# Start-up load of the vector parameters split over three DMA queues, and an earlier down-bias and residual step at the end of the expert sequence

A Trainium2 kernel in raw Bass, reviewed for correctness before it was run.

## The reference

~~~python
import math
import jax, jax.numpy as jnp
from jax import lax
import numpy as np
D_MODEL = 1024
BATCH = 1
SEQ = 256
DEPTH = 1
N_META = 16
CONV_W = D_MODEL // 2
CONV_GROUPS = 8
LRU_W = D_MODEL // 2
LRU_HEADS = 8
D_MIX = CONV_W + LRU_W
D_IN = 2 * CONV_W + 2 * LRU_W
CONV_K = 31
LRU_CONV_K = 4
RG_C = 8.0
N_EXPERTS = 32
TOP_K = 4
D_EXPERT = D_MODEL
SWIGLU_ALPHA = 1.702
SWIGLU_LIMIT = 7.0
NORM_EPS = 1e-6
LN_EPS = 1e-5
kernel_name = "hymba_conformer_rglru_moe_block"
def rms_norm(x, g):
    x32 = x.astype(jnp.float32)
    y = x32 * lax.rsqrt(jnp.mean(x32 * x32, axis=-1, keepdims=True) + NORM_EPS)
    return (y * g.astype(jnp.float32)).astype(x.dtype)
def layer_norm(x, g, b):
    x32 = x.astype(jnp.float32)
    mu = jnp.mean(x32, axis=-1, keepdims=True)
    xc = x32 - mu
    y = xc * lax.rsqrt(jnp.mean(xc * xc, axis=-1, keepdims=True) + LN_EPS)
    return (y * g.astype(jnp.float32) + b.astype(jnp.float32)).astype(x.dtype)
def causal_depthwise_conv(x, w, b):
    k = w.shape[0]
    xp = jnp.pad(x, ((0, 0), (k - 1, 0), (0, 0)))
    y = lax.conv_general_dilated(
        xp, w[:, None, :].astype(x.dtype), window_strides=(1,), padding="VALID",
        dimension_numbers=("NWC", "WIO", "NWC"), feature_group_count=x.shape[-1])
    return y + b.astype(x.dtype)
def conformer_conv_group(val, gate, dw_w, dw_b, ln_g, ln_b):
    u = val * jax.nn.sigmoid(gate)
    u = causal_depthwise_conv(u, dw_w, dw_b)
    u = layer_norm(u, ln_g, ln_b)
    return jax.nn.silu(u)
def _lru_combine(left, right):
    a1, b1 = left
    a2, b2 = right
    return a1 * a2, a2 * b1 + b2
def rg_lru(x, w_a, b_a, w_x, b_x, lam):
    bsz, t, c = x.shape
    xh = x.reshape(bsz, t, LRU_HEADS, c // LRU_HEADS)
    r = jax.nn.sigmoid(jnp.einsum("bthi,hij->bthj", xh, w_a).reshape(bsz, t, c) + b_a)
    i = jax.nn.sigmoid(jnp.einsum("bthi,hij->bthj", xh, w_x).reshape(bsz, t, c) + b_x)
    r32 = r.astype(jnp.float32)
    log_a = -RG_C * r32 * jax.nn.softplus(-lam.astype(jnp.float32))
    a = jnp.exp(log_a)
    mult = jnp.sqrt(-jnp.expm1(2.0 * log_a))
    is_start = (jnp.arange(t) == 0)[None, :, None]
    mult = jnp.where(is_start, 1.0, mult)
    bterm = mult * (i.astype(jnp.float32) * x.astype(jnp.float32))
    _, h = lax.associative_scan(_lru_combine, (a, bterm), axis=1)
    return h.astype(x.dtype)
def griffin_group(xin, gin, conv_w, conv_b, w_a, b_a, w_x, b_x, lam):
    y = jax.nn.gelu(gin, approximate=True)
    u = causal_depthwise_conv(xin, conv_w, conv_b)
    u = rg_lru(u, w_a, b_a, w_x, b_x, lam)
    return u * y
def moe_ffn(u, w_router, b_router, w_gu, b_gu, w_down, b_down):
    bsz, t, d = u.shape
    tok = u.reshape(bsz * t, d)
    logits = (tok @ w_router + b_router).astype(jnp.float32)
    vals, idx = lax.top_k(logits, TOP_K)
    wts = jax.nn.softmax(vals, axis=-1)
    gates = jnp.einsum("nk,nke->ne", wts, jax.nn.one_hot(idx, N_EXPERTS, dtype=jnp.float32))
    gates = gates.astype(tok.dtype)
    def expert_step(acc, xs):
        wgu, bgu, wd, bd, g = xs
        hgu = tok @ wgu + bgu
        x_glu = jnp.minimum(hgu[:, 0::2], SWIGLU_LIMIT)
        x_lin = jnp.clip(hgu[:, 1::2], -SWIGLU_LIMIT, SWIGLU_LIMIT)
        act = x_glu * jax.nn.sigmoid(SWIGLU_ALPHA * x_glu) * (x_lin + 1.0)
        out = act @ wd + bd
        return acc + g[:, None] * out, None
    acc, _ = lax.scan(expert_step, jnp.zeros_like(tok), (w_gu, b_gu, w_down, b_down, gates.T))
    return acc.reshape(bsz, t, d)
def setup_inputs(seed: int = 0) -> dict:
    key = jax.random.key(seed)
    ks = jax.random.split(key, 24)
    f32 = jnp.float32
    L = DEPTH
    nrm = lambda k, shape, fan_in: jax.random.normal(k, shape, f32) * (fan_in ** -0.5)
    small = lambda k, shape, s=0.02: jax.random.normal(k, shape, f32) * s
    blk = LRU_W // LRU_HEADS
    u = jax.random.uniform(ks[14], (L, LRU_W), f32, 0.9, 0.999)
    a0 = u ** (1.0 / RG_C)
    lam = jnp.log(a0) - jnp.log1p(-a0)
    return {
        "x": jax.random.normal(ks[0], (BATCH, SEQ, D_MODEL), f32),
        "meta_tokens": jax.random.normal(ks[1], (N_META, D_MODEL), f32),
        "g_mix": 1.0 + small(ks[2], (L, D_MODEL)),
        "w_in": nrm(ks[3], (L, D_MODEL, D_IN), D_MODEL),
        "conv_dw_w": nrm(ks[4], (L, CONV_K, CONV_W), CONV_K),
        "conv_dw_b": small(ks[5], (L, CONV_W)),
        "conv_ln_g": 1.0 + small(ks[6], (L, CONV_W)),
        "conv_ln_b": small(ks[7], (L, CONV_W)),
        "lru_conv_w": nrm(ks[8], (L, LRU_CONV_K, LRU_W), LRU_CONV_K),
        "lru_conv_b": small(ks[9], (L, LRU_W)),
        "lru_wa": nrm(ks[10], (L, LRU_HEADS, blk, blk), blk),
        "lru_ba": small(ks[11], (L, LRU_W)),
        "lru_wx": nrm(ks[12], (L, LRU_HEADS, blk, blk), blk),
        "lru_bx": small(ks[13], (L, LRU_W)),
        "lru_lambda": lam,
        "w_out": nrm(ks[15], (L, D_MIX, D_MODEL), D_MIX),
        "g_ffn": 1.0 + small(ks[16], (L, D_MODEL)),
        "w_router": nrm(ks[17], (L, D_MODEL, N_EXPERTS), D_MODEL),
        "b_router": small(ks[18], (L, N_EXPERTS), 0.01),
        "w_gate_up": nrm(ks[19], (L, N_EXPERTS, D_MODEL, 2 * D_EXPERT), D_MODEL),
        "b_gate_up": small(ks[20], (L, N_EXPERTS, 2 * D_EXPERT)),
        "w_down": nrm(ks[21], (L, N_EXPERTS, D_EXPERT, D_MODEL), D_EXPERT),
        "b_down": small(ks[22], (L, N_EXPERTS, D_MODEL)),
        "g_final": 1.0 + small(ks[23], (D_MODEL,)),
    }
def reference(x, meta_tokens, g_mix, w_in, conv_dw_w, conv_dw_b, conv_ln_g, conv_ln_b,
              lru_conv_w, lru_conv_b, lru_wa, lru_ba, lru_wx, lru_bx, lru_lambda, w_out,
              g_ffn, w_router, b_router, w_gate_up, b_gate_up, w_down, b_down, g_final):
    bsz = x.shape[0]
    meta = jnp.broadcast_to(meta_tokens[None].astype(x.dtype), (bsz, N_META, D_MODEL))
    h = jnp.concatenate([meta, x], axis=1)
    for l in range(DEPTH):
        u = rms_norm(h, g_mix[l])
        z = u @ w_in[l]
        c_val, c_gate, r_x, r_gate = jnp.split(
            z, [CONV_W, 2 * CONV_W, 2 * CONV_W + LRU_W], axis=-1)
        conv_out = conformer_conv_group(c_val, c_gate, conv_dw_w[l], conv_dw_b[l],
                                        conv_ln_g[l], conv_ln_b[l])
        lru_out = griffin_group(r_x, r_gate, lru_conv_w[l], lru_conv_b[l], lru_wa[l], lru_ba[l],
                                lru_wx[l], lru_bx[l], lru_lambda[l])
        mix = jnp.concatenate([conv_out, lru_out], axis=-1)
        h = h + mix @ w_out[l]
        u = rms_norm(h, g_ffn[l])
        h = h + moe_ffn(u, w_router[l], b_router[l], w_gate_up[l], b_gate_up[l],
                        w_down[l], b_down[l])
    h = rms_norm(h, g_final)
    return h[:, N_META:]
_drawn_inputs = setup_inputs
def setup_inputs(seed=0):
    import zlib
    import numpy as np
    out = dict(_drawn_inputs(seed))
    spreads = {}
    factors = {'lru_ba': 14.985, 'lru_bx': 10.75, 'b_gate_up': 5.563, 'b_down': 6.398, 'g_final': 8.45}
    for name, (base, spread) in spreads.items():
        noise = np.random.default_rng([zlib.crc32(name.encode()), seed]).standard_normal(out[name].shape)
        drawn = base * np.exp(spread * noise) if base else spread * noise
        out[name] = __import__('jax').numpy.asarray(drawn.astype(out[name].dtype))
    for name, factor in factors.items():
        out[name] = (out[name] * factor).astype(out[name].dtype)
    return out
~~~

## The kernel before

This version passed the check below.

Parts that the change does not touch are left out, as marked.

~~~python
import concourse.bass as bass
from concourse import mybir
from concourse.alu_op_type import AluOpType as ALU
from contextlib import ExitStack
import numpy as np
f32 = mybir.dt.float32
bf16 = mybir.dt.bfloat16
i32 = mybir.dt.int32
ACT = mybir.ActivationFunctionType
AX = mybir.AxisListType
P = 128
D = 1024
KD = D // P
META = 16
SEQ = 256
T = META + SEQ
TT = SEQ // P
CW = 512
CC = CW // P
TAPS = 31
LTAPS = 4
NE = 32
TOPK = 4
F2 = 2 * D
SLOTS = 64
EXTRA = SEQ // SLOTS - 1
CAND = EXTRA * NE
XCOLS = 16
ITEMS = NE + XCOLS
TURN = 10
NEG_EPS, LN_EPS = 1e-6, 1e-5
V_CW, V_CB, V_LG, V_LB, V_LW, V_LCB, V_BA, V_BX, V_LAM = 0, 31, 32, 33, 34, 38, 39, 40, 41
NV = 42
BC = 256
NG = 2 * KD
C_ID, C_ONE, C_TRI, C_SLOT = 0, P, 2 * P, 3 * P
C_TRI96 = 4 * P
C_RR = C_TRI96 + CAND
C_THRB = C_RR + CAND
C_IOTA = C_THRB + P
C_EID = C_IOTA + XCOLS
C_THRC = C_EID + 1
C_COLS = C_THRC + 1
# ... lines 44 to 58 left out
def build(nc, x, meta, g_mix, w_in, cdw, cdb, clg, clb, lcw, lcb, lwa, lba, lwx, lbx, lam,
          w_out, g_ffn, w_router, b_router, w_gu, b_gu, w_dn, b_dn, g_final, const, out):
    ctx = ExitStack()
    with ctx:
        def sb(name, cols, dt=f32):
            return ctx.enter_context(nc.sbuf_tensor(name, [P, cols], dt))
        def sem(name):
            return ctx.enter_context(nc.semaphore(name))
        gu_ring = ctx.enter_context(nc.sbuf_tensor("gu_ring", [P, 2, KD, F2], f32))
        dn_ring = ctx.enter_context(nc.sbuf_tensor("dn_ring", [P, KD, D], f32))
        xh = ctx.enter_context(nc.sbuf_tensor("xh", [P, TT, D], f32))
# ... lines 70 to 75 left out
        stage = ctx.enter_context(nc.sbuf_tensor("stage", [P, 2, BC], f32))
        wr = ctx.enter_context(nc.sbuf_tensor("wr", [P, KD, NE], f32))
# ... lines 78 to 97 left out
        metah = gu_ring[0:META, 1, KD - 1, 0:D]
        vrow = gu_ring[0:NV, 1, KD - 2, 0:CW]
        grow = gu_ring[0:NG, 1, KD - 2, CW:CW + P]
        o = 0
# ... lines 102 to 154 left out
        fx = tiny[:, 36:38]
        sel96 = tiny[0:CAND, 80:80 + XCOLS]
        sel32 = tiny[0:NE, 96:96 + XCOLS]
        postT = stage[0:NE, 0, :]
        gateT = wr[0:NE, :, :].rearrange("p k e -> p (k e)")
        ssq = tiny[:, 0:3]
        rstd = tiny[:, 3:6]
        sp4 = tiny[:, 8:12]
        spt = [tiny[:, 12 + 4 * i:16 + 4 * i] for i in range(4)]
        ssq2, rstd2 = tiny[:, 28:30], tiny[:, 30:32]
        ssq3, rstd3 = tiny[:, 40:44], tiny[:, 44:46]
        gfin = gu_ring[:, 1, 0, 0:D]
        bdn = gu_ring[0:NE, 1, 1, 0:D]
        outb = gu_ring[:, 1, 2, :].rearrange("p (t d) -> p t d", t=TT)
        bank = [ctx.enter_context(nc.psum_tensor(f"bank{i}", [P, 512], f32)) for i in range(8)]
        accb = [[bank[0], bank[1]], [bank[2], bank[3]]]
        gub = [bank[4], bank[5]]
        tb, db = bank[6], bank[7]
        def col(v, c):
            return colv[:, c * NV + v:c * NV + v + 1]
        def gcol(k):
            return colv[:, CC * NV + k:CC * NV + k + 1]
        x_in, meta_in, vec_in, cst_in = sem("x_in"), sem("meta_in"), sem("vec_in"), sem("cst_in")
        vec_in_pool = sem("vec_in_pool")
        lruw_in, route_in = sem("lruw_in"), sem("route_in")
        win_in = [sem(f"win_in{p}") for p in range(KD)]
        wout_in = [sem(f"wout_in{j}") for j in range(4)]
        gu_in = [[sem(f"gu_in{s}_{j}") for j in range(KD)] for s in range(2)]
        dn_in = [sem(f"dn_in{j}") for j in range(4)]
        gu_used = [sem("gu_used0"), sem("gu_used1")]
        dn_used = sem("dn_used")
        wout_used = sem("wout_used")
        dv = sem("dve_step")
        pool_step, bd_zero = sem("pool_step"), sem("bd_zero")
        bias_in = [sem("bias_in0"), sem("bias_in1")]
        vecT, vec_ok = sem("vecT"), sem("vec_ok")
        diag_ok, c3_ps, c3_ok = sem("diag_ok"), sem("c3_ps"), sem("c3_ok")
        rinv0_ok, ms_ok, rt_ok, un_ok = sem("rinv0_ok"), sem("ms_ok"), sem("rt_ok"), sem("un_ok")
        uT_ps, uT_dve, uT_act = sem("uT_ps"), sem("uT_dve"), sem("uT_act")
        z_ps, z_dve, z_act = sem("z_ps"), sem("z_dve"), sem("z_act")
        sp_act, sp_dve = sem("sp_act"), sem("sp_dve")
        lu_ok, lg_ps, lg_act = sem("lu_ok"), sem("lg_ps"), sem("lg_act")
        gelu_ok, sq_ok, rinv_ok = sem("gelu_ok"), sem("sq_ok"), sem("rinv_ok")
        yc_ok, mean_ps, xc_ok, sq2_ok, var_ps = (sem(n) for n in ("yc_ok", "mean_ps", "xc_ok", "sq2_ok", "var_ps"))
        lnv_ok, lns_ok, yn_ok, lsig_ok = sem("lnv_ok"), sem("lns_ok"), sem("yn_ok"), sem("lsig_ok")
        mix_ok, h_ps, h_ok = sem("mix_ok"), sem("h_ps"), sem("h_ok")
        ss2_ok, ms2_ok, rt2_ok = sem("ss2_ok"), sem("ms2_ok"), sem("rt2_ok")
        hT_ps, hT_ok, wr_ok, lg2_ps = sem("hT_ps"), sem("hT_ok"), sem("wr_ok"), sem("lg2_ps")
        lgT_ps, lgT_ok, rinv2_ok, xn_ok = sem("lgT_ps"), sem("lgT_ok"), sem("rinv2_ok"), sem("xn_ok")
        ex_in, ex_ok, mask_ok, pos_ps = sem("ex_in"), sem("ex_ok"), sem("mask_ok"), sem("pos_ps")
        x_dve, x_pe, q_ok = sem("x_dve"), sem("x_pe"), sem("q_ok")
        oh_ok, gath_ps, xg_ok = sem("oh_ok"), sem("gath_ps"), sem("xg_ok")
        glu_ok, gu_read, sg_ok, act_ok = sem("glu_ok"), sem("gu_read"), sem("sg_ok"), sem("act_ok")
        gT_ps, gT_ok, aT_ps, aT_ok = sem("gT_ps"), sem("gT_ok"), sem("aT_ps"), sem("aT_ok")
        y_ps, y_ok, acc_ps = sem("y_ps"), sem("y_ok"), sem("acc_ps")
        tail_in, gfin_in, fin_dve, fin_ss, bd_ps, ms3_ok, rt3_ok, out_ok, out_done = (
            sem(n) for n in ("tail_in", "gfin_in", "fin_dve", "fin_ss", "bd_ps", "ms3_ok", "rt3_ok", "out_ok", "out_done"))
        w_in_v = w_in[0].rearrange("(k p) (b c n) -> p k b c n", p=P, b=4, c=CC)
        w_out_v = w_out[0].rearrange("(k p) n -> p k n", p=P)
        gu_v = w_gu[0].rearrange("e (k p) n -> p e k n", p=P)
        dn_v = w_dn[0].rearrange("e (k p) n -> p e k n", p=P)
        vec_rows = [(V_CW, TAPS, cdw[0]), (V_CB, 1, cdb), (V_LG, 1, clg), (V_LB, 1, clb), (V_LW, LTAPS, lcw[0]),
                    (V_LCB, 1, lcb), (V_BA, 1, lba), (V_BX, 1, lbx), (V_LAM, 1, lam)]
        block = ctx.enter_context(nc.Block())
        @block.sync
        def _(sp):
            for t in range(TT):
                sp.dma_start(xh[:, t, :], x[0, t * P:(t + 1) * P, :]).then_inc(x_in, 16)
            sp.dma_start(cst[:, :], const).then_inc(cst_in, 16)
            for p in range(KD):
                piece = gu_ring[:, 0, p, :].rearrange("p (k b n) -> p k b n", k=KD, b=2)
                for b in range(2):
                    sp.dma_start(piece[:, :, b, :], w_in_v[:, :, 2 * (p // CC) + b, p % CC, :]).then_inc(win_in[p], 16)
            for j in range(4):
                sp.dma_start(dn_ring[:, 2 * j:2 * j + 2, :], w_out_v[:, 2 * j:2 * j + 2, :]).then_inc(wout_in[j], 16)
            def gu_load(s, e, done):
                for j in range(KD):
                    sp.wait_ge(gu_used[s], done * KD + (j + 1))
                    sp.dma_start(gu_ring[:, s, j, :], gu_v[:, e, j, :]).then_inc(gu_in[s][j], 16)
            def dn_load(e, done):
                for j in range(4):
                    if j < 3:
                        sp.wait_ge(dn_used, done * 3 + (j + 1))
                    else:
                        sp.wait_ge(y_ps, done + 1)
                    sp.dma_start(dn_ring[:, 2 * j:2 * j + 2, :], dn_v[:, e, 2 * j:2 * j + 2, :]).then_inc(dn_in[j], 16)
            sp.wait_ge(vecT, 1)
            sp.wait_ge(uT_ps, KD)
            for j in range(KD):
                sp.dma_start(gu_ring[:, 1, j, :], gu_v[:, 0, j, :]).then_inc(gu_in[1][j], 16)
            for j in list(range(4, KD)) + list(range(4)):
                if j >= 4:
                    sp.wait_ge(z_ps, j + 1)
                else:
                    sp.wait_ge(mix_ok, 3)
                    sp.wait_ge(wout_used, 3)
                sp.dma_start(gu_ring[:, 0, j, :], gu_v[:, 1, j, :]).then_inc(gu_in[0][j], 16)
            for j in range(4):
                if j < 3:
                    sp.wait_ge(wout_used, j + 1)
                else:
                    sp.wait_ge(h_ps, 2 * TT)
                sp.dma_start(dn_ring[:, 2 * j:2 * j + 2, :], dn_v[:, 0, 2 * j:2 * j + 2, :]).then_inc(dn_in[j], 16)
            with sp.Fori(1, TURN) as g:
                gu_load(1, g * 2, g - 1)
                dn_load(g * 2 - 1, g * 2 - 2)
                gu_load(0, g * 2 + 1, g - 1)
                dn_load(g * 2, g * 2 - 1)
            gu_load(1, TURN * 2, TURN - 1)
            dn_load(TURN * 2 - 1, TURN * 2 - 2)
            dn_load(TURN * 2, TURN * 2 - 1)
            gu_load(0, TURN * 2 + 1, TURN - 1)
            dn_load(TURN * 2 + 1, TURN * 2)
            with sp.Fori(TURN + 1, NE // 2 - 1) as g:
                gu_load(1, g * 2, g - 1)
                dn_load(g * 2, g * 2 - 1)
                gu_load(0, g * 2 + 1, g - 1)
                dn_load(g * 2 + 1, g * 2)
            gu_load(1, NE - 2, NE // 2 - 2)
            dn_load(NE - 2, NE - 3)
            gu_load(0, NE - 1, NE // 2 - 2)
            sp.wait_ge(gu_used[1], NE // 2 * KD)
            sp.dma_start(bdn, b_dn[0]).then_inc(tail_in, 16)
            sp.dma_start(gfin, g_final.partition_broadcast(P)).then_inc(gfin_in, 16)
            dn_load(NE - 1, NE - 2)
            sp.wait_ge(q_ok, 1)
            n_x = sp.value_load(qi[0:1, XCOLS:XCOLS + 1], min_val=0, max_val=XCOLS - 1)
            with sp.If(n_x > 0):
                with sp.Fori(0, n_x) as q:
                    e = sp.value_load(qi[0:1, bass.ds(q, 1)], min_val=0, max_val=NE - 1)
                    gu_load(0, e, q + (NE // 2 - 1))
                    dn_load(e, q + (NE - 1))
            for t in range(TT):
                for b in range(2):
                    h = slice(512 * b, 512 * b + 512)
                    sp.wait_ge(out_ok, 2 * t + b + 1)
                    sp.dma_start(out[0, t * P:(t + 1) * P, h], outb[:, t, h]).then_inc(out_done, 16)
            sp.wait_ge(out_done, 32 * TT)
        @block.gpsimd
        def _(pool):
            for r, n, src in vec_rows[1::2]:
                pool.dma_start(vrow[r:r + n, :], src).then_inc(vec_in_pool, 16)
            def bias_load(c):
                at = slice(BC * c, BC * c + BC)
                for part in range(3):
                    pool.dma_start(stage[part * NE:(part + 1) * NE, c % 2, :], b_gu[0, :, at]).then_inc(bias_in[c % 2], 16)
            bias_load(0)
            bias_load(1)
            pool.dma_start(wr[:, :, :], w_router[0].rearrange("(k p) e -> p k e", p=P)).then_inc(route_in, 16)
            pool.dma_start(brow, b_router[0].partition_broadcast(P)).then_inc(route_in, 16)
            pool.wait_ge(uT_ps, KD)
            nc.gpsimd.memset(bdiag[:, :, :], 0.0).then_inc(bd_zero, 1)
            pool.wait_ge(bd_zero, 1)
            for w, src in enumerate((lwa, lwx)):
                s4 = src[0].rearrange("(c h) i j -> h i c j", h=2)
                for h in range(2):
                    pool.dma_start(bdiag[64 * h:64 * h + 64, CC * w:CC * (w + 1), 64 * h:64 * h + 64], s4[h]).then_inc(lruw_in, 16)
            steps = 0
            for c in range(F2 // BC):
                at = slice(BC * c, BC * c + BC)
                st = stage[:, c % 2, :]
                pool.wait_ge(bias_in[c % 2], 48 * (c // 2 + 1))
                for part in range(3):
                    for r0 in range(part, 3) if part else (0,):
                        rows_ = slice(r0 * NE, (r0 + 1) * NE) if part else slice(0, CAND)
                        nc.gpsimd.tensor_copy(biasp[rows_, at], st[rows_, :]).then_inc(pool_step, 1)
                        steps += 1
                        pool.wait_ge(pool_step, steps)
                    if part < 2:
                        rows_ = slice(2 * NE, 3 * NE) if part else slice(0, CAND)
                        nc.gpsimd.tensor_tensor(st[rows_, :], st[rows_, :], biasp[rows_, at], ALU.subtract).then_inc(pool_step, 1)
                        steps += 1
                        pool.wait_ge(pool_step, steps)
                if c + 2 < F2 // BC:
                    bias_load(c + 2)
        bias_steps = F2 // BC * 6
        @block.scalar
        def _(act):
            act.dma_start(metah, meta).then_inc(meta_in, 16)
            act.dma_start(grow[0:KD, :], g_mix[0].rearrange("(k n) -> k n", k=KD)).then_inc(vec_in, 16)
            act.dma_start(grow[KD:2 * KD, :], g_ffn[0].rearrange("(k n) -> k n", k=KD)).then_inc(vec_in, 16)
            for r, n, src in vec_rows[0::2]:
                act.dma_start(vrow[r:r + n, :], src).then_inc(vec_in, 16)
            act.wait_ge(ms_ok, 1)
            nc.scalar.activation(rstd, rstd, ACT.Sqrt).then_inc(rt_ok, 1)
            act.wait_ge(rinv0_ok, 1)
            nc.scalar.activation(unat[:, 1, :], xh[:, 1, :], ACT.Copy, scale=rstd[:, 1:2]).then_inc(un_ok, 1)
            act.wait_ge(sp_dve, 1)
            nc.scalar.activation(spt[1], spt[0], ACT.Exp, scale=-1.0).then_inc(sp_act, 1)
            act.wait_ge(vec_ok, 1)
            for k in range(1, KD, 2):
                act.wait_ge(uT_ps, k + 1)
                nc.scalar.activation(uT[:, k, :], bank[k][:, 0:T], ACT.Copy, scale=gcol(k)).then_inc(uT_act, 1)
            def diagonals(lo, hi):
                for k in range(lo, hi):
                    nc.scalar.activation(diag[:, k, :], ident, ACT.Copy, scale=col(V_CW + k, CC - 1)).then_inc(diag_ok, 1)
            for c in range(CC):
                act.wait_ge(z_ps, c + 1)
                if c:
                    act.wait_ge(z_dve, c)
                nc.scalar.activation(sig, bank[2 * (c % 2) + 1][:, 0:T], ACT.Sigmoid).then_inc(z_act, 1)
                if c == 1:
                    diagonals(0, TAPS // 2)
                if c == 2:
                    diagonals(TAPS // 2, TAPS)
            def lru_copies(c):
                act.wait_ge(z_ps, CC + c + 1)
                b = 2 * (c % 2)
                nc.scalar.activation(rx[:, c, 3:3 + T], bank[b][:, 0:T], ACT.Copy).then_inc(z_act, 1)
                nc.scalar.activation(rg[:, c, META:], bank[b + 1][:, META:T], ACT.Copy).then_inc(z_act, 1)
            def lru_gate(c):
                act.wait_ge(lg_ps, c + 1)
                nc.scalar.activation(ltau[:, c, :], bank[6][:, 0:T], ACT.Sigmoid, bias=col(V_BA, c)).then_inc(lg_act, 1)
                nc.scalar.activation(li[:, c, :], bank[7][:, 0:T], ACT.Sigmoid, bias=col(V_BX, c)).then_inc(lg_act, 1)
                act.wait_ge(lg_act, 3 * c + 1)
                nc.scalar.activation(ltau[:, c, :], ltau[:, c, :], ACT.Tanh, scale=sp4[:, c:c + 1]).then_inc(lg_act, 1)
            def lru_sqrt(c):
                act.wait_ge(rinv_ok, c + 2)
                act.wait_ge(lg_act, 3 * (c + 2))
                nc.scalar.activation(ltau[:, c:c + 2, :], ltau[:, c:c + 2, :], ACT.Sqrt, scale=4.0).then_inc(sq_ok, 1)
            lru_copies(0)
            act.wait_ge(c3_ps, 1)
            nc.scalar.activation(yc[:, CC - 1, :], bank[4][:, 0:SEQ], ACT.Identity, bias=col(V_CB, CC - 1)).then_inc(c3_ok, 1)
            act.wait_ge(sp_dve, 2)
            lru_gate(0)
            act.wait_ge(xc_ok, 1)
            nc.scalar.activation(lnsq, yc[:, :, :], ACT.Square).then_inc(sq2_ok, 1)
            lru_copies(1)
            act.wait_ge(lnv_ok, 1)
            nc.scalar.activation(acc2, acc2, ACT.Sqrt).then_inc(lns_ok, 1)
            act.wait_ge(yn_ok, 1)
            for c in range(CC):
                nc.scalar.activation(lnsq[:, c, :], yc[:, c, :], ACT.Sigmoid, bias=col(V_LB, c), scale=col(V_LG, c)).then_inc(lsig_ok, 1)
            lru_copies(2)
            lru_gate(1)
            lru_sqrt(0)
            lru_copies(3)
            act.wait_ge(z_act, CC + 2 * CC)
            nc.scalar.activation(rg[:, :, META:], rg[:, :, META:], ACT.Gelu_apprx_tanh).then_inc(gelu_ok, 1)
            lru_gate(2)
            lru_gate(3)
            lru_sqrt(2)
            def h_square(t):
                act.wait_ge(h_ok, 2 * t + 2)
                nc.scalar.activation(xn[:, t, :], xh[:, t, :], ACT.Square, accum_out=ssq2[:, t:t + 1]).then_inc(ss2_ok, 1)
            def h_copy(t, b):
                act.wait_ge(hT_ps, 2 * t + b + 1)
                nc.scalar.activation(hT[:, t, 4 * b:4 * b + 4, :], bank[4 + 2 * t + b][:, :].rearrange("p (k n) -> p k n", k=4), ACT.Copy).then_inc(hT_ok, 1)
            def h_root(t):
                act.wait_ge(ms2_ok, t + 1)
                nc.scalar.activation(rstd2[:, t:t + 1], rstd2[:, t:t + 1], ACT.Sqrt).then_inc(rt2_ok, 1)
# ... lines 406 to 419 left out
            nc.scalar.activation(ex[:, :, :], ex[:, :, :], ACT.Exp).then_inc(ex_ok, 1)
            def expert(n, first=False):
                act.wait_ge(gT_ps, n + 1)
                if not first:
# ... lines 424 to 430 left out
                nc.scalar.activation(yv, db[:, :], ACT.Copy).then_inc(y_ok, 1)
            expert(0, first=True)
            with act.Fori(1, NE) as n:
                expert(n)
            act.wait_ge(q_ok, 1)
            n_x = act.value_load(qi[0:1, XCOLS:XCOLS + 1], min_val=0, max_val=XCOLS - 1)
            with act.If(n_x > 0):
                with act.Fori(0, n_x) as q:
                    expert(q + NE)
            nc.scalar.activation(tiny[:, 38:39], tiny[:, 39:40], ACT.Sqrt).then_inc(fin_ss, 1)
            act.wait_ge(bd_ps, 1)
# ... lines 442 to 449 left out
        def _(v):
# ... lines 451 to 459 left out
            V = nc.vector
# ... lines 461 to 503 left out
            for c in range(CC - 1):
# ... lines 505 to 507 left out
                for k in range(TAPS):
                    src = gpad[:, c, META + k:META + k + SEQ]
                    a = two_sums[k % 2]
                    if k == 0:
                        last[0] = mark(V.tensor_scalar(a, src, col(V_CW, c), col(V_CB, c), ALU.mult, ALU.add))
                    elif k == 1:
                        last[1] = mark(V.tensor_scalar(a, src, col(V_CW + 1, c), None, ALU.mult))
                    else:
                        v.wait_ge(dv, last[k % 2])
                        last[k % 2] = mark(V.scalar_tensor_tensor(a, src, col(V_CW + k, c), a, ALU.mult, ALU.add))
                    if (c, k) in between:
                        glu(between[c, k])
# ... lines 520 to 638 left out
            def list_places():
                v.wait_ge(x_pe, 2)
                link(V.tensor_copy(fx[c9, 1:2], bank[2][c9, 1:2]))
                V.tensor_scalar(sel96, cst[c9, C_IOTA:C_IOTA + XCOLS], fx[c9, 1:2], fx[c9, 0:1], ALU.is_equal, ALU.mult).then_inc(x_dve, 1)
            base = step[0] + 1
            def expert(n, s, use, between=None):
                one_hot(n + 1)
                for t in range(TT):
                    ins = V.tensor_scalar(wonehot[:, t, :], slot_no, post[:, t, bass.ds(n, 1)], gatet[:, t, bass.ds(n, 1)], ALU.is_equal, ALU.mult)
                ins.then_inc(oh_ok, 1)
                if between:
                    between()
                v.wait_ge(gu_used[s], use * KD)
                for b in range(2):
                    glu_v = gub[b][:, :].rearrange("p (n two) -> p n two", two=2)
                    h = slice(256 * b, 256 * b + 256)
                    ins = V.tensor_scalar(xglu[:, h], glu_v[:, :, 0], 7.0, None, ALU.min)
                ins.then_inc(glu_ok, 1)
                for b in range(2):
                    glu_v = gub[b][:, :].rearrange("p (n two) -> p n two", two=2)
                    h = slice(256 * b, 256 * b + 256)
                    ins = V.tensor_scalar(lin[:, h], glu_v[:, :, 1], 7.0, -7.0, ALU.min, ALU.max)
                ins.then_inc(gu_read, 1)
                v.wait_ge(gu_read, n + 1)
                v.wait_ge(glu_ok, n + 1)
                V.scalar_tensor_tensor(lin, lin, 1.0, xglu, ALU.add, ALU.mult).then_inc(dv, 1)
                v.wait_ge(dv, n + (base + 1))
                v.wait_ge(sg_ok, n + 1)
                V.tensor_tensor(actv, lin, sigm, ALU.mult).then_inc(act_ok, 1)
                gathered(n + 1)
            expert(0, 1, 1, between=list_places)
            v.wait_ge(x_pe, 3)
            V.tensor_copy(postT, tb[0:NE, 0:SEQ])
            V.tensor_copy(gateT, tb[0:NE, SEQ:2 * SEQ])
            V.tensor_copy(sel32, db[0:NE, 0:XCOLS])
            V.tensor_copy(selt[c9, NE:], db[c9, XCOLS:2 * XCOLS])
            V.tensor_copy(qi[0:1, :], db[0:1, 2 * XCOLS:3 * XCOLS + 1]).then_inc(x_dve, 1)
            expert(1, 0, 1)
            v.wait_ge(x_pe, 4)
            for i, table in enumerate((post, gatet)):
                src = db[:, 2 * XCOLS * i:2 * XCOLS * (i + 1)].rearrange("p (t q) -> p t q", t=TT)
                ins = V.tensor_copy(table[:, :, NE:], src)
            ins.then_inc(q_ok, 1)
            v.wait_ge(q_ok, 1)
            with v.Fori(1, NE // 2) as g:
                expert(g * 2, 1, g + 1)
                expert(g * 2 + 1, 0, g + 1)
            v.wait_ge(q_ok, 1)
            n_x = v.value_load(qi[0:1, XCOLS:XCOLS + 1], min_val=0, max_val=XCOLS - 1)
            with v.If(n_x > 0):
                with v.Fori(0, n_x) as q:
                    expert(q + NE, 0, q + (NE // 2 + 1))
            v.wait_ge(gfin_in, 16)
            for t in range(TT):
                ts = slice(t, t + 1)
                v.wait_ge(fin_ss, 2 * t + 3)
                V.tensor_tensor(rstd3[:, ts], ssq3[:, 2 * t:2 * t + 1], ssq3[:, 2 * t + 1:2 * t + 2], ALU.add).then_inc(fin_dve, 1)
                v.wait_ge(fin_dve, 2 * t + 1)
                V.tensor_scalar(rstd3[:, ts], rstd3[:, ts], 1.0 / D, NEG_EPS, ALU.mult, ALU.add).then_inc(ms3_ok, 1)
                v.wait_ge(rt3_ok, t + 1)
                V.reciprocal(rstd3[:, ts], rstd3[:, ts]).then_inc(fin_dve, 1)
                v.wait_ge(fin_dve, 2 * t + 2)
                for b in range(2):
                    h = slice(512 * b, 512 * b + 512)
                    V.scalar_tensor_tensor(outb[:, t, h], accb[t][b][:, :], rstd3[:, ts], gfin[:, h], ALU.mult, ALU.mult).then_inc(out_ok, 1)
        @block.tensor
        def _(pe):
            mm = nc.tensor.matmul
            pe.wait_ge(cst_in, 16)
            pe.wait_ge(vec_in, 16 * 7)
            pe.wait_ge(vec_in_pool, 16 * 4)
            for c in range(CC):
                nc.tensor.transpose(bank[7][:, c * NV:(c + 1) * NV], vrow[:, c * P:(c + 1) * P], ident[0:NV, 0:NV])
            nc.tensor.transpose(bank[7][:, CC * NV:CC * NV + NG], grow, ident[0:NG, 0:NG]).then_inc(vecT, 1)
            pe.wait_ge(un_ok, 3)
            for k in range(KD):
                ks = slice(k * P, (k + 1) * P)
                if k == KD - 1:
                    pe.wait_ge(vec_ok, 1)
                nc.tensor.transpose(bank[k][:, 0:META], metah[:, ks], ident[0:META, 0:META])
                for t in range(TT):
                    ins = nc.tensor.transpose(bank[k][:, META + t * P:META + (t + 1) * P], unat[:, t, ks], ident)
                ins.then_inc(uT_ps, 1)
            pe.wait_ge(uT_dve, KD // 2)
            pe.wait_ge(uT_act, KD // 2)
            def z_piece(p):
                pe.wait_ge(win_in[p], 32)
                if 2 <= p < 6:
                    pe.wait_ge(z_dve, p - 1)
                if p >= 6:
                    pe.wait_ge(z_act, CC + 2 * (p - 5))
                w = gu_ring[:, 0, p, :].rearrange("p (k b n) -> p k b n", k=KD, b=2)
                for b in range(2):
                    t0 = META if b and p >= CC else 0
                    for k in range(KD):
                        ins = mm(bank[2 * (p % 2) + b][:, t0:T], w[:, k, b, :], uT[:, k, t0:], start=(k == 0), stop=(k == KD - 1))
                ins.then_inc(z_ps, 1)
            def lru_gates(c):
                pe.wait_ge(lu_ok, c + 1)
                if c:
                    pe.wait_ge(lg_act, 3 * c - 1)
                mm(bank[6][:, 0:T], bdiag[:, c, :], lu[:, c, :], start=True, stop=True)
                mm(bank[7][:, 0:T], bdiag[:, CC + c, :], lu[:, c, :], start=True, stop=True).then_inc(lg_ps, 1)
            for p in range(CC + 1):
                z_piece(p)
            pe.wait_ge(z_dve, CC)
            for k in range(TAPS):
                if k == 0:
                    pe.wait_ge(diag_ok, TAPS // 2)
                if k == TAPS // 2:
                    pe.wait_ge(diag_ok, TAPS)
                ins = mm(bank[4][:, 0:SEQ], diag[:, k, :], gpad[:, CC - 1, META + k:META + k + SEQ],
                         start=(k == 0), stop=(k == TAPS - 1))
            ins.then_inc(c3_ps, 1)
            pe.wait_ge(lruw_in, 64)
            lru_gates(0)
            pe.wait_ge(yc_ok, CC - 1)
            pe.wait_ge(c3_ok, 1)
            for c in range(CC):
                ins = mm(bank[4][:, 0:SEQ], ones, yc[:, c, :], start=(c == 0), stop=(c == CC - 1))
            ins.then_inc(mean_ps, 1)
            z_piece(CC + 1)
            pe.wait_ge(sq2_ok, 1)
            for c in range(CC):
                ins = mm(bank[5][:, 0:SEQ], ones, lnsq[:, c, :], start=(c == 0), stop=(c == CC - 1))
            ins.then_inc(var_ps, 1)
            z_piece(CC + 2)
            lru_gates(1)
            z_piece(CC + 3)
            lru_gates(2)
            def out_proj(t, b, k):
                if k in (CC, CC + 1):
                    m = rg[:, k - CC, META + t * P:META + (t + 1) * P]
                else:
                    m = mixT[:, k, t * P:(t + 1) * P]
                return mm(bank[2 * t + b][:, :], m, dn_ring[:, k, 512 * b:512 * b + 512],
                          start=(k == 0), stop=(k == KD - 1))
            pe.wait_ge(z_act, CC + 2 * CC)
            pe.wait_ge(mix_ok, 1)
            for k in range(CC + 2):
# ... lines 779 to 843 left out
            pe.wait_ge(pool_step, bias_steps)
            def expert(n, s, loads, first=False, between=None, before_turn=None, before_down=None):
                pe.wait_ge(xg_ok, n * 2 + 2)
                if not first:
# ... lines 848 to 861 left out
                        between()
                if before_turn:
                    before_turn()
                pe.wait_ge(oh_ok, n * 2 + 3)
                for t in range(TT):
                    ins = nc.tensor.transpose(tb[:, t * P:(t + 1) * P], wonehot[:, t, :], ident)
                ins.then_inc(gT_ps, 1)
                gather(n + 1, n * 2 + 3)
                pe.wait_ge(act_ok, n + 1)
                pe.wait_ge(gT_ok, n + 1)
                for c in range(4):
                    ins = nc.tensor.transpose(tb[:, c * P:(c + 1) * P], actv[:, c * P:(c + 1) * P], ident)
                ins.then_inc(aT_ps, 1)
                if before_down:
                    before_down()
                pe.wait_ge(aT_ok, n + 1)
                pe.wait_ge(xg_ok, n * 2 + 4)
                for k in range(KD):
                    if k % 2 == 0:
                        pe.wait_ge(dn_in[k // 2], n * 16 + 16)
                    at = (k % 4) * P + (k // 4) * SLOTS
                    for h in range(2):
                        ins = mm(db[64 * h:64 * h + 64, :], actT[:, at:at + SLOTS], dn_ring[:, k, 512 * h:512 * h + 512],
                                 start=(k == 0), stop=(k == KD - 1))
                    if k % 2 and k < KD - 1:
                        ins.then_inc(dn_used, 1)
                ins.then_inc(y_ps, 1)
                pe.wait_ge(y_ok, n + 1)
                for t in range(TT):
                    for h in range(2):
                        ins = mm(accb[t][h][:, :], gT[64 * h:64 * h + 64, t * P:(t + 1) * P], yv[64 * h:64 * h + 64, :],
                                 start=first, stop=True, skip_group_check=True)
                ins.then_inc(acc_ps, 1)
            def list_places():
                pe.wait_ge(x_dve, 1)
                mm(bank[2][c9, 1:2], cst[c9, C_TRI96:C_TRI96 + CAND], fx[c9, 0:1], start=True, stop=True).then_inc(x_pe, 1)
            def wait_places():
                pe.wait_ge(x_dve, 2)
            def wait_list():
                pe.wait_ge(x_dve, 3)
            def add_b_down():
                pe.wait_ge(tail_in, 16)
                for t in range(TT):
                    for b in range(2):
                        mm(accb[t][b][:, :], gateT[:, t * P:(t + 1) * P], bdn[:, 512 * b:512 * b + 512],
                           start=False, stop=True, skip_group_check=True)
                        mm(accb[t][b][:, :], ident, xh[:, t, 512 * b:512 * b + 512],
                           start=False, stop=True, skip_group_check=True)
            expert(0, 1, 1, first=True, between=list_places, before_down=wait_places)
            for i, table in enumerate((post, gatet)):
                for t in range(TT):
                    nc.tensor.transpose(tb[0:NE, i * SEQ + t * P:i * SEQ + (t + 1) * P], table[:, t, 0:NE], ident)
            mm(db[0:NE, 0:XCOLS], cst[c9, C_RR:C_RR + NE], sel96, start=True, stop=True)
            mm(db[c9, XCOLS:2 * XCOLS], cst[c9, C_RR:C_RR + CAND], sel96, start=True, stop=True)
            mm(db[0:1, 2 * XCOLS:3 * XCOLS], cst[c9, C_EID:C_EID + 1], sel96, start=True, stop=True)
            mm(db[0:1, 3 * XCOLS:3 * XCOLS + 1], fx[c9, 0:1], ones[c9, 0:1], start=True, stop=True).then_inc(x_pe, 1)
            expert(1, 0, 1, before_turn=wait_list)
            for i, table in enumerate((postT, gateT)):
                for t in range(TT):
                    o_ = db[:, (2 * i + t) * XCOLS:(2 * i + t + 1) * XCOLS]
                    ins = mm(o_, table[:, t * P:(t + 1) * P], sel32, start=True, stop=(i == 1))
                    if i == 0:
                        ins = mm(o_, cst[c9, C_THRB:C_THRB + P], sel96, start=False, stop=True)
            ins.then_inc(x_pe, 1)
            pe.wait_ge(q_ok, 1)
            with pe.Fori(1, NE // 2 - 1) as g:
                expert(g * 2, 1, g + 1)
                expert(g * 2 + 1, 0, g + 1)
            expert(NE - 2, 1, NE // 2)
            expert(NE - 1, 0, NE // 2, before_down=add_b_down)
            n_x = pe.value_load(qi[0:1, XCOLS:XCOLS + 1], min_val=0, max_val=XCOLS - 1)
            with pe.If(n_x > 0):
                with pe.Fori(0, n_x) as q:
                    expert(q + NE, 0, q + (NE // 2 + 1))
            nc.tensor.matmul(db[:, 0:1], ones, ones[:, 0:1], start=True, stop=True).then_inc(bd_ps, 1)
def kernel(**inputs):
    import numpy as _np
    import concourse.bacc as _bacc
    from concourse import mybir as _mybir
    from concourse.bass_utils import run_bass_kernel_spmd as _run
    nc = _bacc.Bacc("TRN2", target_bir_lowering=False, num_devices=1)
    names = ["x", "meta_tokens", "g_mix", "w_in", "conv_dw_w", "conv_dw_b", "conv_ln_g", "conv_ln_b",
             "lru_conv_w", "lru_conv_b", "lru_wa", "lru_ba", "lru_wx", "lru_bx", "lru_lambda", "w_out",
             "g_ffn", "w_router", "b_router", "w_gate_up", "b_gate_up", "w_down", "b_down", "g_final"]
    arrays, args = {}, []
    for name in names + ["shape_constants"]:
        a = constants() if name == "shape_constants" else _np.ascontiguousarray(inputs[name])
        arrays[f"in_{name}"] = a
        args.append(nc.dram_tensor(f"in_{name}", a.shape, _mybir.dt.from_np(a.dtype), kind="ExternalInput").ap())
    out = nc.dram_tensor("out_0", (1, SEQ, D), _mybir.dt.float32, kind="ExternalOutput").ap()
    build(nc, *args, out)
    r = _run(nc, [arrays], core_ids=[0])
    return r.results[0]["out_0"]
~~~

## The change

The nine small parameter rows that the start-up transposes need are now issued from SP, ACT and GpSimd in runs of four, three and two, so that no queue holds back the first transposes. At the tail, the down-bias table and the final gain are fetched as soon as expert 30 has released its half of the gate/up ring, ahead of expert 31's gate/up weights. The tensor engine then adds the bias product and the residual to the accumulators between experts 30 and 31, while those weights arrive, rather than inside expert 31.

~~~diff
--- before.py
+++ after.py
@@ -220,8 +220,10 @@
         def _(sp):
             for t in range(TT):
                 sp.dma_start(xh[:, t, :], x[0, t * P:(t + 1) * P, :]).then_inc(x_in, 16)
             sp.dma_start(cst[:, :], const).then_inc(cst_in, 16)
+            for r, n, src in vec_rows[0:4]:
+                sp.dma_start(vrow[r:r + n, :], src).then_inc(vec_in, 16)
             for p in range(KD):
                 piece = gu_ring[:, 0, p, :].rearrange("p (k b n) -> p k b n", k=KD, b=2)
                 for b in range(2):
                     sp.dma_start(piece[:, :, b, :], w_in_v[:, :, 2 * (p // CC) + b, p % CC, :]).then_inc(win_in[p], 16)
@@ -271,12 +273,12 @@
                 gu_load(0, g * 2 + 1, g - 1)
                 dn_load(g * 2 + 1, g * 2)
             gu_load(1, NE - 2, NE // 2 - 2)
             dn_load(NE - 2, NE - 3)
-            gu_load(0, NE - 1, NE // 2 - 2)
             sp.wait_ge(gu_used[1], NE // 2 * KD)
             sp.dma_start(bdn, b_dn[0]).then_inc(tail_in, 16)
             sp.dma_start(gfin, g_final.partition_broadcast(P)).then_inc(gfin_in, 16)
+            gu_load(0, NE - 1, NE // 2 - 2)
             dn_load(NE - 1, NE - 2)
             sp.wait_ge(q_ok, 1)
             n_x = sp.value_load(qi[0:1, XCOLS:XCOLS + 1], min_val=0, max_val=XCOLS - 1)
             with sp.If(n_x > 0):
@@ -291,9 +293,9 @@
                     sp.dma_start(out[0, t * P:(t + 1) * P, h], outb[:, t, h]).then_inc(out_done, 16)
             sp.wait_ge(out_done, 32 * TT)
         @block.gpsimd
         def _(pool):
-            for r, n, src in vec_rows[1::2]:
+            for r, n, src in vec_rows[7:]:
                 pool.dma_start(vrow[r:r + n, :], src).then_inc(vec_in_pool, 16)
             def bias_load(c):
                 at = slice(BC * c, BC * c + BC)
                 for part in range(3):
@@ -332,9 +334,9 @@
         def _(act):
             act.dma_start(metah, meta).then_inc(meta_in, 16)
             act.dma_start(grow[0:KD, :], g_mix[0].rearrange("(k n) -> k n", k=KD)).then_inc(vec_in, 16)
             act.dma_start(grow[KD:2 * KD, :], g_ffn[0].rearrange("(k n) -> k n", k=KD)).then_inc(vec_in, 16)
-            for r, n, src in vec_rows[0::2]:
+            for r, n, src in vec_rows[4:7]:
                 act.dma_start(vrow[r:r + n, :], src).then_inc(vec_in, 16)
             act.wait_ge(ms_ok, 1)
             nc.scalar.activation(rstd, rstd, ACT.Sqrt).then_inc(rt_ok, 1)
             act.wait_ge(rinv0_ok, 1)
@@ -704,10 +706,10 @@
         @block.tensor
         def _(pe):
             mm = nc.tensor.matmul
             pe.wait_ge(cst_in, 16)
-            pe.wait_ge(vec_in, 16 * 7)
-            pe.wait_ge(vec_in_pool, 16 * 4)
+            pe.wait_ge(vec_in, 16 * 9)
+            pe.wait_ge(vec_in_pool, 16 * 2)
             for c in range(CC):
                 nc.tensor.transpose(bank[7][:, c * NV:(c + 1) * NV], vrow[:, c * P:(c + 1) * P], ident[0:NV, 0:NV])
             nc.tensor.transpose(bank[7][:, CC * NV:CC * NV + NG], grow, ident[0:NG, 0:NG]).then_inc(vecT, 1)
             pe.wait_ge(un_ok, 3)
@@ -927,9 +929,10 @@
             with pe.Fori(1, NE // 2 - 1) as g:
                 expert(g * 2, 1, g + 1)
                 expert(g * 2 + 1, 0, g + 1)
             expert(NE - 2, 1, NE // 2)
-            expert(NE - 1, 0, NE // 2, before_down=add_b_down)
+            add_b_down()
+            expert(NE - 1, 0, NE // 2)
             n_x = pe.value_load(qi[0:1, XCOLS:XCOLS + 1], min_val=0, max_val=XCOLS - 1)
             with pe.If(n_x > 0):
                 with pe.Fori(0, n_x) as q:
                     expert(q + NE, 0, q + (NE // 2 + 1))
~~~

## The check

The check is the build for the chip, then a run in the instruction-level simulator with its race detector on. The run must end, and the outputs must be finite and agree with the reference within bounds. The ways it can end:

A. it passes
B. a data race: two accesses to the same memory (SBUF, PSUM or DRAM) that nothing orders, a PSUM bank conflict among them
C. a semaphore race: a wait that different increments can meet, or an increment or clear that is not ordered with a wait and can change what the wait sees
D. deadlock or hang: instructions wait on each other for ever, whether the build finds the cycle, the simulator stops, or the run times out
E. NaN or inf turns up in an output or on the way
F. wrong values: finite, but they differ from the reference by more than the check allows
G. a read of memory that was never written or still holds another tile's data, or an access out of bounds
H. the build refuses the kernel: no space, an operand or instruction that the hardware rules do not allow, or a check of the builder such as low-precision accumulation
I. the chip stops the program with an error

## The review, before the run

**Parameter rows.** `vec_rows` has nine entries. The slices `[0:4]`, `[4:7]` and `[7:]` cover each once: SP 4, ACT 3, Pool 2.

- `vec_in` receives 4 from SP, 3 from ACT and the 2 `grow` loads. That is 9 × 16 = 144, matching `pe.wait_ge(vec_in, 16 * 9)`.
- `vec_in_pool` receives 2 × 16, matching `16 * 2`.

Two queues now raise `vec_in`, which is the new pattern here. The wait asks for the whole total, so no subset of DMAs can satisfy it. `un_ok` is already handled this way: the shown ACT code adds one of the three that PE awaits. `vec_in_pool` stays on the Pool queue alone. No other visible line waits on either semaphore.

**`vrow` memory.** It lies in `gu_ring[.., 1, KD-2, ..]`, and the row ranges are disjoint. SP's neighbouring loads go to `xh`, `cst`, ring half 0 and `dn_ring`. SP overwrites half 1 only after `sp.wait_ge(vecT, 1)`. That follows the transposes, which follow all eleven loads. Safe.

**SP order at the tail.** Half 1 serves experts 0, 2, …, 30, which is 16 uses of 8 pieces. `sp.wait_ge(gu_used[1], NE // 2 * KD)` asks for 128 and is met once expert 30 has read its last gate/up piece. `bdn` and `gfin` then land in pieces 1 and 0 of half 1. No later `gu_load` targets half 1, since the extra loop uses half 0. `outb` is piece 2, and DVE writes it only after `fin_ss`, behind `bd_ps`.

**Deadlock.** This is the place that deserves the least trust, because SP now withholds expert 31's gate/up weights until expert 30 has used its own.
- Expert 30 needs its half-1 weights and its `dn_ring` pieces. Both `gu_load(1, NE - 2, ...)` and `dn_load(NE - 2, NE - 3)` come before the wait.
- Those loads wait on expert 28 (`gu_used[1]` up to 120) and expert 29 (`dn_used` 88 to 90, `y_ps` 30).
- PE's `add_b_down()` then waits for `tail_in`, which needs only `gu_used[1]` at 128, completed by expert 30, already issued earlier in PE's stream.
- `gu_load(0, NE - 1, 14)` waits for `gu_used[0]` of 113 to 120, supplied by expert 29, the fifteenth use of half 0.
- `dn_load(NE - 1, NE - 2)` needs `dn_used` 91 to 93 and `y_ps` 31, all from expert 30.

No cycle. The gather for expert 31 inside expert 30 reads tokens, not expert weights.

**Accumulators.** `accb` is banks 0–3. Expert 0 opens it with `start=first`. `add_b_down` and later experts use `start=False`, so moving the addition changes only the order of an fp32 sum. ACT and DVE read these banks after `bd_ps`, raised by PE's last matmul. The shown DVE and ACT code of experts 30 and 31 does not touch them, so the move brings no bank conflict.

**Operands of the early addition.** DVE writes `gateT` before the third `x_dve`, which PE awaited in `wait_list` during expert 1. `xh` already holds the residual hidden state and no shown line writes it after `h_ok`. `bdn` is guarded by `tail_in`. All are ready before expert 31.

**Counts elsewhere.** Expert 31 still waits for 16 loads per half-0 piece, and the issue count is unchanged. The extra items still wait from `q + (NE // 2 - 1)`. The `dn_in` count per expert is unchanged.

**Shapes, build, numerics.** The same source and destination views are used; plain fp32 copies are legal on the SP queue. No new allocation or operand form appears. The tail never reads unwritten memory.

The remaining risk is a wait on `vec_in` or `vec_in_pool` in omitted lines, or a detector that objects to one semaphore raised from two queues.

Chances: A 93%, B 2%, C 2%, D 1%, E 0.3%, F 0.7%, G 0.4%, H 0.4%, I 0.2%.

Forecast: A

## The result

The version passed the check.

## Which parts matter

Each of these was run through the same check:

- the change without its part at lines 224 to 224 (from `for p in range(KD):`) of the kernel before: deadlocked ("DeadlockException: Deadlock detected! / simulate(): machine quiescent with 19 timeline(s) still parked — deadlock: /   core 0 I-1130: parked on SemWait { wait: SyncWait { sync_type: semaphore, id: 148, ant_name: Some("vecT"), wait_mode: sem_ge_imm, wait_value: Some(1), wait_reg: None }, receive_overhead_ns: 7 }")
- the change without its part at lines 275 to 275 (from `gu_load(0, NE - 1, NE // 2 - 2)`) of the kernel before: failed with a data race ("RaceCondition: Single-core race (core 0) / WRITE(gu_ring) without proper synchronization with prior op WRITE(gu_ring) that updates gu_in0_0 to 256, but this WRITE only waited on gu_in0_0 >= 240. Both are SDMA packets (numbered per (queue, engine) ring, over the whole run, in the order their producers registered them): prior is packets on HWDGE queue of SP (qSPDynamicHW) engines 0,1,2,3,4,5,6,7,8,9,10,11,12,13,14,15 (#399 on engine 0); current is packets on HWDGE queue of SP (qSPDynamicHW) engines 0,1,2,3,4,5,6,7,8,9,10,11,12,13,14,15 (#409 on engine 0): ")
- the change without its part at lines 708 to 931 (from `pe.wait_ge(vec_in, 16 * 7)`) of the kernel before: failed with a semaphore race ("SemaphoreRace: PE (I-1894) waits for semaphore $102 vec_in >= 112, which can be met by Activation (I-905) (incremented it to 16), Activation (I-906) (incremented it to 32), SP (I-55) (incremented it to 48), Activation (I-907) (incremented it to 64), SP (I-56) (incremented it to 80), Activation (I-908) (incremented it to 96), SP (I-57) (incremented it to 112) and also by SP (I-55) (incremented it to 48), Activation (I-907) (incremented it to 64), SP (I-56) (incremented it to 80), Activation (I-908) (incremented it to 96), SP (I-57) (incremented it to 112)")

## Why

**Start-up count.** The nine entries of `vec_rows` are split as `[0:4]` on SP, `[4:7]` on ACT and `[7:]` on Pool. `vec_in` gets four increments of 16 from SP and five from ACT (three rows and the two `grow` loads), 144 in all. That is exactly what `pe.wait_ge(vec_in, 16 * 9)` asks for, so only the complete set of loads can satisfy it, in whatever order SP and ACT finish. `vec_in_pool` gets 32, matching `16 * 2`.

Two runs decide this point.
- With the old PE part kept, the checker reported a semaphore race on `vec_in >= 112`. Nine increments from two engines exist and seven suffice, so different increments can meet the wait. That run also kept `pe.wait_ge(vec_in_pool, 16 * 4)`, which two Pool loads cannot reach. The message reports the race alone.
- With SP's four row loads left out, `vec_in` can reach only 5 × 16 = 80. In code order, PE's wait for 144 stands before the transposes whose last one raises `vecT`. SP's `sp.wait_ge(vecT, 1)` stands after its start-up loads. PE therefore never raises `vecT`, and SP parks on it; the message shows a parked wait for `vecT`. PE's own place comes from the counts, since the message names only the `vecT` wait.

**Row memory.** `vrow` lies in piece `KD - 2` of ring half 1. SP writes that half with expert 0's weights only after `sp.wait_ge(vecT, 1)`, so SP's own row loads, issued earlier, are consumed first.

**Moved weight load.** Expert 31's `gu_load(0, NE - 1, NE // 2 - 2)` must occur once. The run that kept the old line beside the new one had a data race between two writes of `gu_ring`. Both copies wait for the same `gu_used[0]` value, 14 × 8 + 1 = 113 for piece 0. That value comes from expert 29's use, which had waited for `gu_in0_0` at 15 × 16 = 240. The prior write raises it to 256, and nothing makes the second write wait for that. Both being on SP's queue did not count as order.

**Tail order.** SP withholds expert 31's gate/up weights until `sp.wait_ge(gu_used[1], NE // 2 * KD)`, that is 128, which the sixteenth use of half 1 completes: expert 30. Expert 30's own loads, `gu_load(1, NE - 2, NE // 2 - 2)` and `dn_load(NE - 2, NE - 3)`, stand before that wait. On PE, `add_b_down()` stands after `expert(NE - 2, 1, NE // 2)`, so its `pe.wait_ge(tail_in, 16)` depends on no later PE instruction. Calling it before expert 30 would close a cycle: PE would wait for `tail_in`, and SP would wait for expert 30 before loading `bdn` (not run).

**Buffers and accumulators at the tail.** `bdn` and `gfin` occupy pieces 1 and 0 of half 1, and no later `gu_load` targets that half. The additions use `start=False`, as do all experts after the first, so moving them changes only the order of the fp32 sum. The pass shows that the result stays within bounds. `gateT` was already read by PE's own matmuls after expert 1, and `bd_ps` still comes from PE's last matmul, after all accumulation.

**Not settled.** No run isolates the move of `add_b_down()`, since the run without PE's part stopped at start-up. The tail argument therefore rests on the code and the pass. Whether the new order is faster is not shown.

## On a chip

The Trainium skill's DMA page says that a HWDGE copy's semaphore can jump early and that only the full increment means the data landed; waiting for all 144 respects this across the SP and ACT queues. Whether the start-up and the tail gain any time on a chip rests on nothing shown.

## The review in hindsight

The forecast was right. The step that decided the start-up was the count of 9 × 16 = 144 with the remark that "no subset of DMAs can satisfy it"; the semaphore race at 112 confirms that reasoning from the other side. The note that "the issue count is unchanged" covered the moved `gu_load`, whose duplicate the runs show to be a data race.

The review gave least trust to the tail deadlock and closed it with values: 128 for half 1, 113 to 120 for half 0, 91 to 93 for `dn_used`. None of the runs with a part left out tests that chain by itself. Its closing worry about "a detector that objects to one semaphore raised from two queues" is answered for this case: the checker accepted the shared semaphore at the full total and refused it at a partial one.

## What to carry to other kernels

When loads move between queues, recount every semaphore they raise and change the waits in the same edit. In these runs two engines could share a semaphore when the wait asked for the whole total; seven of nine was reported as a semaphore race, and a total that could not be reached deadlocked. When a DMA is moved, check that the old issue is gone: here a second copy met the same buffer-free wait and raced with the first, even on one queue.
